# A change to a kernel

A Trainium2 kernel in raw Bass. Each change is traced through the code before it is run; then its result is given, and at the end why.

## The inputs

From the reference program:

~~~python
D_MODEL = 1024
BATCH = 1
SEQ = 512
DEPTH = 1
HEAD_DIM = 64
N_HEADS = 8
N_KV_HEADS = 2
GROUP = N_HEADS // N_KV_HEADS
WINDOW = 128
BLOCK = 128
ATTN_SCALE = HEAD_DIM ** -0.5
ATTN_WIDTH = N_HEADS * HEAD_DIM
KV_WIDTH = N_KV_HEADS * HEAD_DIM
CONV_GROUPS = 8
CONV_WIDTH = CONV_GROUPS * 64
CONV_K = 3
IN_WIDTH = ATTN_WIDTH + 2 * KV_WIDTH + 3 * CONV_WIDTH + 2 * D_MODEL
D_FF = 2816
FFN_CONV_K = 3
NORM_EPS = 1e-5
DEPTH_2 = 2
CHUNK = 64
MIX_WIDTH = D_MODEL
ATT_HEADS = 8
ATT_HEAD_DIM = 64
ATT_WIDTH = ATT_HEADS * ATT_HEAD_DIM
LEFT_CHUNKS = 8
BAND = (LEFT_CHUNKS + 1) * CHUNK
REL_CLIP = 256
RET_HEADS = 4
RET_HEAD_DIM = 128
RET_WIDTH = RET_HEADS * RET_HEAD_DIM
SPLIT_WIDTHS = (ATT_WIDTH, ATT_WIDTH, ATT_WIDTH, ATT_WIDTH,
                RET_WIDTH, RET_WIDTH, RET_WIDTH, RET_WIDTH)
IN_WIDTH_2 = sum(SPLIT_WIDTHS)
EPS = 1e-6
ROPE_BASE = 10000.0
NEG_INF = -1e30
_drawn_inputs = setup_inputs
def setup_inputs(seed=0):
    out = dict(first_inputs(seed))
    for name, value in second_inputs(seed + 1).items():
        if name != "x":
            out[name + "_2"] = value
    return out
def setup_inputs(seed=0):
    import zlib
    import numpy as np
    out = dict(_drawn_inputs(seed))
    spreads = {}
    factors = {'sinks': 7.599, 'ffn_norm': 2.922, 'rel_bias_2': 8.0, 'final_gain_2': 2.867}
    for name, (base, spread) in spreads.items():
        noise = np.random.default_rng([zlib.crc32(name.encode()), seed]).standard_normal(out[name].shape)
        drawn = base * np.exp(spread * noise) if base else spread * noise
        out[name] = __import__('jax').numpy.asarray(drawn.astype(out[name].dtype))
    for name, factor in factors.items():
        out[name] = (out[name] * factor).astype(out[name].dtype)
    return out
~~~

## The kernel

This version passes the check below. Parts that the changes do not touch are left out, as marked.

~~~python
import numpy as np
import concourse.bass as bass
from concourse import mybir
from contextlib import ExitStack
def block_then_hybrid_layers(
    nc, x, mix_norm, w_in, b_in, sinks, conv_w, w_attn_branch, w_conv_branch, w_out, ffn_norm, w_up,
    ffn_conv_w, w_down, final_norm, positions_2, norm_gain_2, w_in_2, w_out_2, rel_rev, final_gain_2,
    const_a, const_d, out,
):
    F32 = mybir.dt.float32
    F32R = mybir.dt.float32r
    I32 = mybir.dt.int32
    ALU = mybir.AluOpType
    ACT = mybir.ActivationFunctionType
    class Counter:
        def __init__(self, sem):
            self.sem, self.n = sem, 0
    class Line(Counter):
        def __init__(self, sem):
            super().__init__(sem)
            self.items, self.past = [], {}
        def put(self, ins, after, done, step):
# ... lines 23 to 27 left out
            self.past.update(need)
            if done is not None:
                done.n += step
            self.items.append(([(s.sem, v) for s, v in need.items()], ins, done, step))
            return (done, done.n) if done is not None else None
        def play(self, e):
            for waits, ins, done, step in self.items:
                for sem, val in waits:
                    e.wait_ge(sem, val)
                i = ins(e)
                if done is not None:
                    i.then_inc(done.sem, step)
    def flat(toks):
        if toks is None:
            return
        if isinstance(toks, tuple) and len(toks) == 2 and isinstance(toks[0], Counter):
            yield toks
            return
        for t in toks:
            yield from flat(t)
    ctx = ExitStack()
    with ctx:
        sem = lambda n: ctx.enter_context(nc.semaphore(n))
        PE, DV, AC, PO, SP = (Line(sem("s_" + n)) for n in ("pe", "dve", "act", "pool", "sp"))
        top = [(nc.sbuf_base + 31) // 32 * 32]
        limit = nc.sbuf_usable_end // 32 * 32
        def at(name, floats, off, dt=F32):
            assert off + 4 * floats <= limit, (name, off + 4 * floats, limit)
            return nc.alloc_sbuf_tensor_at(name, [128, floats], dt, offset=off)
        def sb(name, floats, dt=F32):
            off = top[0]
            top[0] += (4 * floats + 31) // 32 * 32
            return at(name, floats, off, dt)
        NRAW, NW = 5, 4
        RAW = sb("raw", NRAW * 1024)
        WHI = sb("whi", NW * 1024, F32R)
        WLO = sb("wlo", NW * 1024, F32R)
        H = sb("h", 4096)
        x0_off = top[0]
        X0H, X0L = sb("x0h", 4096, F32R), sb("x0l", 4096, F32R)
        x1_off = top[0]
        X1H, X1L = sb("x1h", 4096, F32R), sb("x1l", 4096, F32R)
        XTM = at("xtm", 4096, x1_off)
        RB = sb("rb", 512)
        CA = sb("ca", 456)
        ones_off = top[0]
        ONESR = sb("ones", 128, F32R)
        FOLD = at("fold", 128, ones_off)
        COLS = sb("cols", 288)
        STAT = sb("stat", 272)
        SMX = sb("smx", 64)
        ROT = sb("rot", 1024)
        DEC = sb("dec", 2048)
        TMP = sb("tmp", 3072)
        pool_off = top[0]
        def pool_plan(prefix, plan):
            off, got = pool_off, []
            for name, floats, dt in plan:
                got.append(at(prefix + name, floats, off, dt))
                off += (4 * floats + 31) // 32 * 32
            return got
        XMH, XML, PA, PTA, ZC, ROWS = pool_plan("a_", [
            ("xmh", 4096, F32R), ("xml", 4096, F32R), ("p", 1024, F32), ("pt", 2048, F32R),
            ("zc", 514 * 2 + 512 * 2, F32), ("rows", 384, F32)])
        RX = at("rx", 512, (pool_off + 4 * (4096 * 2 + 1024 + 2048 + 514 * 2 + 512 * 2 + 384) + 31) // 32 * 32)
        _, UB, CB = pool_plan("f_", [("sums", 2048, F32), ("u", 4 * 514, F32), ("c", 4 * 512, F32)])
        SETS, PB, PTB, S2, MB = pool_plan("b_", [
            ("sets", 8192, F32R), ("p", 2560, F32), ("pt", 2560, F32R),
            ("s2", 1024, F32), ("m", 1024, F32)])
        SUMS = at("sums", 1024, pool_off)
        SQ = at("sq", 1024, pool_off + 4 * 1024)
        NRM = at("nrm", 96, pool_off + 4 * 4096)
        RB2 = at("rb2", 512, x1_off + 4 * (4096 + 5 * 512))
        RC = at("rc", 512, x1_off + 4 * (4096 + 6 * 512))
        RS = at("rs", 512, x1_off + 4 * (4096 + 7 * 512))
        GAIN = at("gain", 1024, x0_off)
        OUTB = at("outb", 4096, x0_off + 4 * 4096)
        DIAG = at("diag", 1024, pool_off + 4 * 4608, F32R)
        YB = at("yb", 512, pool_off - 4 * 512)
        PS = [ctx.enter_context(nc.psum_tensor(f"ps{i}", [128, 512], F32)) for i in range(8)]
        bank_free = {i: [] for i in range(8)}
        def claim(bank):
            free, bank_free[bank] = bank_free[bank], None
            assert free is not None, bank
            return free
        ONES = ONESR[:, :].bitcast(F32)
        IDENT = CA[:, 0:128]
        MASKN = CA[:, 128:384]
        INVF = CA[:, 384:385]
        SGN = CA[:, 385:386]
        TWOPI = CA[:, 386:387]
        AHEAD = CA[:, 387:451]
        TURN = [part * 2.0 ** (-12 * i - 12) for i, part in enumerate((0x28B, 0xE60, 0xDB9, 0x391, 0x054))]
        def f32(ap):
            return ap.bitcast(F32)
        def act(o, i, func=ACT.Copy, scale=1.0, bias=None, accum=None, after=()):
            kw = {"scale": scale}
            if bias is not None:
                kw["bias"] = bias
            if accum is not None:
                kw["accum_out"] = accum
            return AC.put(lambda e: e.activation(o, i, func, **kw), after, AC, 1)
        def tt(o, a, b, op, after=(), on=DV):
            return on.put(lambda e: e.tensor_tensor(o, a, b, op), after, on, 1)
        def stt(o, a, s, b, op0, op1, after=()):
            return DV.put(lambda e: e.scalar_tensor_tensor(o, a, s, b, op0, op1), after, DV, 1)
        def ts(o, a, s1, s2, op0, op1=None, after=(), on=DV):
            if op1 is None:
                return on.put(lambda e: e.tensor_scalar(o, a, s1, None, op0), after, on, 1)
            return on.put(lambda e: e.tensor_scalar(o, a, s1, s2, op0, op1), after, on, 1)
        def copy(o, a, after=(), on=DV):
            return on.put(lambda e: e.tensor_copy(o, a), after, on, 1)
        def ttr(o, a, b, op0, op1, init, accum, after=()):
            return DV.put(lambda e: e.tensor_tensor_reduce(o, a, b, 1.0, init, op0, op1, accum), after, DV, 1)
        def blocks(o, i, after=()):
            return DV.put(lambda e: e.transpose(o, i), after, DV, 1)
        def add_up(o, i, after=()):
            return DV.put(lambda e: e.tensor_reduce(o, i, mybir.AxisListType.X, ALU.add), after, DV, 1)
        def memset(o, v, after=(), on=PO):
            return on.put(lambda e: e.memset(o, v), after, on, 1)
        def mm(o, l, r, start, stop, after=(), mark=False):
            return PE.put(lambda e: e.matmul(o, l, r, start=start, stop=stop), after, PE if mark else None, 1)
        def tr(o, i, ident, after=(), mark=False):
            return PE.put(lambda e: e.transpose(o, i, ident), after, PE if mark else None, 1)
        def dma(o, i, done, after=()):
            return SP.put(lambda e: e.dma_start(o, i), after, done, 16)
        agenda, step_no, n_prod = {}, [0], [0]
        def later(n, work):
            agenda.setdefault(step_no[0] + n, []).append(work)
        def begin(work):
            n = next(work, None)
            if n is not None:
                later(n, work)
        def step():
            step_no[0] += 1
            for work in agenda.pop(step_no[0], []):
                begin(work)
        def hook():
            n_prod[0] += 1
            if n_prod[0] % 8 == 0:
                step()
        def at_once(work):
            for _ in work:
                pass
        def halves_later(hi, lo, src, after, free=()):
            th = act(hi, src, after=[after, free])
            yield 1
            return th, tt(lo, src, f32(hi), ALU.subtract, after=[after, th, free])
        class Slots:
            def __init__(self, aps):
                self.aps, self.free, self.i = aps, [[] for _ in aps], -1
            def take(self):
                self.i += 1
                k = self.i % len(self.aps)
                free, self.free[k] = self.free[k], None
                assert free is not None
                return k, self.aps[k], free
        def cols(n, used=[0]):
            used[0] += n
            assert used[0] <= 272
            return STAT[:, used[0] - n:used[0]]
        plan = []
        def kview(w):
            return w.rearrange("(k p) c -> p k c", p=128)
        def plan_fm(w, m, k0=0, nk=8, on_pool=False):
            plan.append(([(0, nk, kview(w)[:, k0:k0 + nk, 128 * m:128 * m + 128])], nk, 128, on_pool))
        def plan_tm(w, k0, c0, nk, n):
            plan.append(([(0, nk, kview(w)[:, k0:k0 + nk, c0:c0 + n])], nk, n, False))
        raw_sems = [Counter(sem(f"s_raw{i}")) for i in range(NRAW)]
        class Stream:
            def __init__(self):
                self.n_dma = self.n_split = self.n_take = 0
                self.raw, self.lo_read, self.hi, self.lo, self.done = {}, {}, {}, {}, {}
            def load(self):
                i = self.n_dma
                if i >= len(plan):
                    return
                self.n_dma += 1
                parts, nk, nc_, _ = plan[i]
                base = 1024 * (i % NRAW)
                for k0, k1, src in parts:
                    dst = RAW[:, base + k0 * nc_:base + k1 * nc_].rearrange("p (k c) -> p k c", c=nc_)
                    self.raw[i] = dma(dst, src, raw_sems[i % NRAW], after=self.lo_read.get(i - NRAW, ()))
            def split(self):
                i = self.n_split
                if i >= len(plan):
                    return
                self.n_split += 1
                parts, nk, nc_, on_pool = plan[i]
                n = nk * nc_
                raw = RAW[:, 1024 * (i % NRAW):1024 * (i % NRAW) + n]
                hi = WHI[:, 1024 * (i % NW):1024 * (i % NW) + n]
                lo = WLO[:, 1024 * (i % NW):1024 * (i % NW) + n]
                free = self.done.get(i - NW, ())
                self.hi[i] = act(hi, raw, after=[self.raw[i], free])
                yield 1
                self.lo[i] = tt(lo, raw, f32(hi), ALU.subtract, after=[self.raw[i], free, self.hi[i]],
                                on=PO if on_pool else DV)
                self.lo_read[i] = self.lo[i]
                self.load()
            def take(self):
                i = self.n_take
                self.n_take += 1
                nk, nc_ = plan[i][1:3]
                b = 1024 * (i % NW)
                v = lambda t: t[:, b:b + nk * nc_].rearrange("p (k c) -> p k c", c=nc_)
                return i, v(WHI), v(WLO)
        W = Stream()
        def product(w, bank, ks, start, stop, last=False, by_k=False):
            i, wh, wl = w
            o = PS[bank][:, :]
# ... lines 239 to 253 left out
            def __init__(self, hi, lo):
                self.hi = hi[:, :].rearrange("p (k c) -> p k c", c=512)
                self.lo = lo[:, :].rearrange("p (k c) -> p k c", c=512)
                self.th, self.tl = {}, {}
            def ks(self, a, b, w0=0):
                return [(w0 + k - a, self, k) for k in range(a, b)]
# ... lines 260 to 262 left out
        T = Slots([TMP[:, 512 * i:512 * i + 512] for i in range(5)])
        def tiles(a):
            return a.rearrange("p (t c) -> p t c", c=128)
        def rsqrt_of(src, n, scale, eps, after, on=DV, c=None):
# ... lines 267 to 284 left out
        def make_diag(r, after):
            c = cols(8)
            rh, rl = c[:, 0:4], c[:, 4:8]
            t = copy(rh.bitcast(F32R), r, after=after)
            t = tt(rl, r, rh, ALU.subtract, after=t)
            for i, part in enumerate((rh, rl)):
                d = tiles(DIAG[:, 512 * i:512 * i + 512])
                t = tt(d, IDENT.unsqueeze(1).broadcast_to([128, 4, 128]), part.unsqueeze(2).broadcast_to([128, 4, 128]),
                       ALU.mult, after=[t, diag_free])
            return t
        def spread_rows(dst, tdiag, bank, free=()):
            mm(PS[bank][:, :], ONESR[:, :], DIAG[:, 0:512], True, False, after=[tdiag, t_ones, claim(bank)])
            tp = mm(PS[bank][:, :], ONESR[:, :], DIAG[:, 512:1024], False, True, mark=True)
            diag_free[:] = [tp]
            ta = act(dst, PS[bank][:, :], after=[tp, free])
            bank_free[bank] = [ta]
            return ta
        def token_sums(n, bank):
            turned = blocks(SQ[:, 0:512 * n], SUMS[:, 0:512 * n], after=[sums_tok[i] for i in range(n)])
            part = SUMS[:, 0:16 * n]
            t = add_up(part, SQ[:, 0:512 * n].rearrange("p (j b) -> p j b", b=32), after=turned)
            yield
            o = PS[bank][:, 0:16 * n]
            yield o, mm(o, FOLD[:, :], part, True, True, after=[t, va["fold"], claim(bank)], mark=True)
        def spread(dst, r, after):
            return blocks(dst.rearrange("p (j b) -> p j b", b=32), r.unsqueeze(2).broadcast_to([128, 16, 32]), after)
        def by_token(r, after):
            o = cols(4)
            for i in range(4):
                t = act(o[32 * i:32 * i + 32, :], r[32 * i:32 * i + 32, i::4], after=after)
            return o, t
        d_x = [Counter(sem(f"s_x{t}")) for t in range(4)]
        d_c = Counter(sem("s_c"))
        d_id = Counter(sem("s_id"))
        d_mix = Counter(sem("s_mix"))
        d_rows = Counter(sem("s_rows"))
        d_snk = Counter(sem("s_snk"))
        d_pos = Counter(sem("s_pos"))
        d_dec = Counter(sem("s_dec"))
        d_m = [Counter(sem(f"s_m{i}")) for i in range(2)]
        d_gain = Counter(sem("s_gain"))
        d_out = Counter(sem("s_out"))
        win, wab, wcb, wo, wup, wdn = w_in[0], w_attn_branch[0], w_conv_branch[0], w_out[0], w_up[0], w_down[0]
        for m in [4, 5, 0, 1, 2, 3]:
            plan_fm(win, m)
        for j in range(4):
            for m in (14 + j, 10 + j, 6 + j):
                plan_fm(win, m, on_pool=m % 2 == 0)
        for m in range(9):
            if m < 8:
                plan_fm(win, 18 + m)
                plan_fm(win, 26 + m)
            if m:
                c = slice(128 * (m - 1), 128 * m)
                plan.append(([(0, 4, kview(wab)[:, :, c]), (4, 8, kview(wcb)[:, :, c])], 8, 128, False))
        for m in range(8):
            plan_fm(wo, m)
        PARTS = [(0, 6), (6, 14), (14, 22)]
# ... lines 343 to 348 left out
        for l in range(2):
# ... lines 350 to 353 left out
            for m in order:
                if m == "v":
                    c0 = next(v_cols)
                    plan_tm(wi2, 0, c0, 4, 256)
                    plan_tm(wi2, 4, c0, 4, 256)
                else:
                    plan_fm(wi2, m)
# ... lines 361 to 363 left out
            else:
                for half in range(2):
                    for k0 in range(0, 8, 2):
                        plan_tm(wo2, k0, 512 * half, 2, 512)
        x2 = x[0].rearrange("(t p) c -> p t c", p=128)
        xt = XTM[:, :].rearrange("p (t c) -> p t c", c=1024)
        rows = [ROWS[:, 0:128], ROWS[:, 128:256], ROWS[:, 256:384]]
        t_ones = memset(ONES[:, :], 1.0)
        t_mix = dma(rows[0][0:8, :], mix_norm[0].rearrange("(a b) -> a b", b=128), d_mix)
        t_id = dma(CA[:, 0:128], const_a[:, 0:128], d_id)
        t_x = []
        for c in range(4):
            t_x.append(dma(xt[:, :, 256 * c:256 * c + 256], x2[:, :, 256 * c:256 * c + 256], d_x[c]))
            if c == 0:
                W.load()
        W.load()
        r0 = 0
        for vec, n in ((b_in, 34), (ffn_norm, 8), (final_norm, 8), (norm_gain_2, 16), (conv_w[0], 12)):
            vec = vec if len(vec.shape) == 1 else vec.rearrange("a b -> (a b)")
            t_rows = dma(rows[1][r0:r0 + n, :], vec.rearrange("(a b) -> a b", b=128), d_rows)
            r0 += n
        fc = ffn_conv_w[0].rearrange("a b -> (a b)").rearrange("(a b) -> a b", b=128)
        t_rows = dma(rows[1][r0:r0 + 4, :], fc[128:132, :], d_rows)
        t_rows = dma(rows[2], fc[0:128, :], d_rows)
        W.load()
        t_snk = dma(COLS[:, 264:272], bass.AP(tensor=sinks.tensor, offset=sinks.offset, ap=[[0, 128], [1, 8]]), d_snk)
        t_c = dma(CA[:, 128:451], const_a[:, 128:451], d_c)
        for _ in range(NRAW - 3):
            W.load()
        act(COLS[:, 280:281], ONES[:, 0:1], after=t_ones)
        MIX = lambda k: COLS[:, k:k + 1]
        BCOL = lambda m: COLS[:, 8 + m:9 + m]
        FFN = lambda k: COLS[:, 42 + k:43 + k]
        FIN = lambda k: COLS[:, 50 + k:51 + k]
        NG2 = lambda k: COLS[:, 66 + k:67 + k]
        CONV = lambda k, j: COLS[:, 74 + 4 * k + j:75 + 4 * k + j]
        QB = lambda j: COLS[:, 218 + j:219 + j]
        HB = lambda j: COLS[:, 222 + j:223 + j]
        FG = lambda k: COLS[:, 238 + k:239 + k]
        SINK, NSINK = COLS[:, 264:272], COLS[:, 272:280]
        def FCONV(k, f):
            i = 44 * k + f
            i = 90 + i if i < 128 else 86 + i - 128
            return COLS[:, i:i + 1]
        for _ in range(9):
            mm(PS[7][:, 0:128], ONES[:, :], ONES[:, :], True, True, after=t_ones)
        tv = tr(PS[0][:, 0:8], rows[0][0:8, :], IDENT[0:8, 0:8], after=[t_mix, t_id], mark=True)
        t_mix = copy(COLS[:, 0:8], PS[0][:, 0:8], after=tv)
        bank_free[0] = [t_mix]
        def vectors_to_columns():
            free = claim(7)
            for i, n, c0 in ((1, 82, 8), (2, 128, 90)):
                tv = tr(PS[7][:, c0:c0 + n], rows[i][0:n, :], IDENT[0:n, 0:n], after=[t_rows, t_id, free], mark=True)
            t = copy(COLS[:, 8:218], PS[7][:, 8:218], after=tv)
            bank_free[7] = [t]
            t = ts(COLS[:, 218:222], COLS[:, 8:12], -0.125, None, ALU.mult, after=t)
# ... lines 420 to 431 left out
            def rest():
                h_tok[k] = act(Hk(k), PS[bank][:, :], after=[X0.tl[k]])
                bank_free[bank] = [X0.tl[k], h_tok[k]]
# ... lines 435 to 461 left out
        rb = {}
        class Banks:
            def __init__(self, ids):
                self.ids, self.i = ids, -1
            def next(self):
                self.i += 1
                return self.ids[self.i % len(self.ids)]
        def scaled(bank, tok):
            k, t, free = T.take()
            a = tt(t, PS[bank][:, :], RB[:, :], ALU.mult, after=[tok, rb["rb"], free])
            bank_free[bank] = [a]
            return k, t, a
        def proj(evac):
            bank = banks.next()
            tok = product(W.take(), bank, X0.ks(0, 8), True, True, last=True)
            begin(evac(bank, tok))
            begin(W.split())
        def first_tiles(evacs, between, done=(), wait=0):
            toks = list(done)
            for i, work in enumerate(between):
                if i >= len(done):
                    b = banks.next()
                    toks.append((b, product(W.take(), b, X0.ks(0, 8), True, True, last=True, by_k=not toks)))
                begin(W.split())
                work()
            for (b, t), ev in zip(toks, evacs):
                if wait:
                    later(wait, ev(b, t))
                else:
                    begin(ev(b, t))
        def backwards(a):
            return tiles(a)[:, :, ::-1]
        def rows_of(e):
            return slice(64 * e, 64 * e + 64), slice(64 - 64 * e, 128 - 64 * e)
        QS = [X1H[:, 512 * h:512 * h + 512] for h in range(8)]
        KH = [X1L[:, 512 * g:512 * g + 512] for g in range(2)]
        KL = [X1L[:, 1024 + 512 * g:1536 + 512 * g] for g in range(2)]
        VV = X1L[:, 2048:3072].rearrange("p (g b c) -> p g b c", g=2, c=128)
# ... lines 500 to 535 left out
        def evac_k(bank, tok):
            k, t, a = scaled(bank, tok)
            yield 1
            qk_tok["k"] = yield from double_k(KH, KL, t, BCOL(4), [a, va["cols"]], t_xdead)
            T.free[k] = qk_tok["k"]
# ... lines 541 to 559 left out
        def evac_q(j):
            def go(bank, tok):
                k, t, free = T.take()
                a = stt(t, PS[bank][:, :], -0.125, RB[:, :], ALU.mult, ALU.mult, after=[tok, rb["rb"], free])
                bank_free[bank] = [a]
                yield 1
                toks = yield from stack_q(QS[2 * j:2 * j + 2], t, QB(j), [a, va["cols"]], t_xdead)
                qk_tok[2 * j], qk_tok[2 * j + 1] = toks
                T.free[k] = toks
            return go
# ... lines 570 to 654 left out
        def conv_taps(c, z, w, after, free):
            t1 = act(c, z[:, 2:514], scale=w[2], after=[after, free])
            yield 1
            t2 = stt(c, z[:, 1:513], w[1], c, ALU.mult, ALU.add, after=[after, t1])
            return [t1, stt(c, z[:, 0:512], w[0], c, ALU.mult, ALU.add, after=t2)]
        def evac_cx(j):
            def go(bank, tok):
                k, t, a = scaled(bank, tok)
                yield 1
                kz, z, free = zs.take()
                conv["z"] = kz, z, act(z[:, 2:514], t, ACT.Identity, bias=BCOL(14 + j), after=[a, free])
                T.free[k] = [conv["z"][2]]
            return go
# ... lines 668 to 679 left out
        def evac_cb(j):
            def go(bank, tok):
                k, t, a = scaled(bank, tok)
                kc, c, tc = conv["c"]
                a = stt(t, t, BCOL(6 + j), c, ALU.add, ALU.mult, after=[a, tc])
                ccs.free[kc] = [a]
                yield 1
                XM.th[4 + j], XM.tl[4 + j] = yield from halves_later(XM.hi[:, 4 + j, :], XM.lo[:, 4 + j, :], t, a)
                T.free[k] = [XM.th[4 + j], XM.tl[4 + j]]
            return go
        va = {}
        def norm_a():
            va["cols"] = vectors_to_columns()
            r, t = rsqrt_of(ss, 4, 1.0 / 1024, 1e-5, t_sq)
            va["diag"] = make_diag(r, t)
            for rest in rests.values():
                rest()
            begin(W.split())
        def spread_a():
            rb["rb"] = spread_rows(RB[:, :], va["diag"], 7)
            t = tt(FOLD[:, 0:32], IDENT[:, 0:32], IDENT[:, 32:64], ALU.add, after=rb["rb"])
            for i in (64, 96):
                t = tt(FOLD[:, 0:32], FOLD[:, 0:32], IDENT[:, i:i + 32], ALU.add, after=t)
            va["fold"] = [copy(FOLD[:, i:i + 32], FOLD[:, 0:32], after=t) for i in (32, 64, 96)]
        banks = Banks([3, 5, 1, 2, 0])
        first_tiles([evac_k, evac_v, evac_q(0)], [norm_a, lambda: None, spread_a], [(0, tok0)])
        banks = Banks([1, 2, 0])
        for j in range(1, 4):
            proj(evac_q(j))
            if j == 2:
                for i, (n, g) in enumerate((n, g) for n in range(4) for g in range(2)):
                    later(3 + 4 * i, unit_a(g, n))
        for j in range(4):
            for ev in (evac_cx, evac_cc, evac_cb):
                proj(ev(j))
        rot = {}
        def rotary_turns():
            R_ = [DEC[:, 0:512], DEC[:, 512:1024], DEC[:, 1024:1536], ROT[:, 512:1024],
                  DEC[:, 1536:2048], TMP[:, 2560:3072], RX[:, :], ROT[:, 0:512]]
            p = lambda o, a, s1, s2, op0, op1=None, after=(): ts(o, a, s1, s2, op0, op1, after=after, on=PO)
            b = lambda o, a, c, op, after=(): tt(o, a, c, op, after=after, on=PO)
            t_pos = dma(R_[0].bitcast(I32), bass.AP(tensor=positions_2.tensor, offset=positions_2.offset,
                                                     ap=[[0, 128], [1, 512]]), d_pos)
            t = copy(R_[1], R_[0].bitcast(I32), after=t_pos, on=PO)
            t = p(R_[0], R_[1], INVF, None, ALU.mult, after=[t, t_c])
            t = p(R_[1], R_[0], 4097.0, None, ALU.mult, after=t)
            t = b(R_[2], R_[1], R_[0], ALU.subtract, after=t)
            t = b(R_[1], R_[1], R_[2], ALU.subtract, after=t)
            t = b(R_[2], R_[0], R_[1], ALU.subtract, after=t)
            t = memset(R_[3], 0.0, after=t)
            magic = 12582912.0
            def whole(dst, tok):
                tok = p(R_[6], dst, magic, -magic, ALU.add, ALU.add, after=tok)
                return b(dst, dst, R_[6], ALU.subtract, after=tok)
            for a, n in ((R_[1], 5), (R_[2], 4)):
                for i in range(n):
                    t = p(R_[4], a, TURN[i], None, ALU.mult, after=t)
                    t = copy(R_[5].bitcast(I32), R_[4], after=t, on=PO)
                    t = copy(R_[6], R_[5].bitcast(I32), after=t, on=PO)
                    t = b(R_[4], R_[4], R_[6], ALU.subtract, after=t)
                    t = b(R_[3], R_[3], R_[4], ALU.add, after=t)
                    t = whole(R_[3], t)
            t = p(R_[7], R_[3], 0.25, None, ALU.add, after=t)
            rot["turns"] = whole(R_[7], t)
        def rotary_sines():
            c = act(ROT[:, 0:512], ROT[:, 0:512], ACT.Sin, scale=TWOPI, after=[rot["turns"], t_c])
            rot["tok"] = [c, act(ROT[:, 512:1024], ROT[:, 512:1024], ACT.Sin, scale=SGN, after=rot["turns"])]
        rotary_turns()
        ths = Slots([ZC[:, 512 * i:512 * i + 512] for i in range(4)])
        for f in ths.free:
            f.extend([conv["c"][2], ccs.free[1]])
        gates = []
        def evac_gate(j):
            def go(bank, tok):
                k, t, a = scaled(bank, tok)
                yield 1
                kk, th, free = ths.take()
                gates.append((kk, th, act(th, t, ACT.Tanh, scale=0.5, bias=HB(j), after=[a, free, ccs.free])))
                T.free[k] = [gates[-1][2]]
            return go
        def merge(m, ba, bc, tok_a, tok_c):
            (ka, tha, t_a), (kc, thc, t_cg) = gates.pop(0), gates.pop(0)
            k1, t1, f1 = T.take()
            k2, t2, f2 = T.take()
            u1 = stt(t1, tha, 1.0, PS[ba][:, :], ALU.add, ALU.mult, after=[tok_a, t_a, f1])
            u2 = stt(t2, thc, 1.0, PS[bc][:, :], ALU.add, ALU.mult, after=[tok_c, t_cg, f2])
            bank_free[ba], bank_free[bc] = [u1], [u2]
            ths.free[ka], ths.free[kc] = [u1], [u2]
            u3 = tt(t1, t1, t2, ALU.add, after=[u1, u2])
            T.free[k2] = [u3]
            yield 1
            X1.th[m], X1.tl[m] = yield from halves_later(X1.hi[:, m, :], X1.lo[:, m, :], t1, u3, att_done)
            T.free[k1] = [X1.th[m], X1.tl[m]]
        def merge_tile(m):
            ba, bc = banks.next(), banks.next()
            w = W.take()
            tok_a = product(w, ba, XM.ks(0, 4), True, True)
            tok_c = product(w, bc, XM.ks(4, 8, 4), True, True, last=True)
            begin(merge(m, ba, bc, tok_a, tok_c))
            begin(W.split())
# ... lines 780 to 830 left out
        def norm_steps(eps, n=1, wait=1, rb2_free=None):
            st = {}
            def go():
                sums = token_sums(n, 7)
                next(sums)
                yield wait
                o, tok = next(sums)
                r, t = rsqrt_of(o, 16 * n, 1.0 / 1024, eps, tok, c=NRM[:, 0:48 * n])
                bank_free[7] = [t]
                rb["rb"] = spread(RB[:, :], r[:, 16 * n - 16:16 * n], [t, rb["rb"]])
                if eps != 1e-5 or n == 2:
                    st["r"] = by_token(r[:, 16 * n - 16:16 * n], t)
                if n == 2:
                    t2 = spread(RB2[:, :], r[:, 0:16], t)
                    for k in range(8):
                        t = tt(Hk(k), Hk(k), RB2[:, :], ALU.mult, after=[t2, h_read[k]], on=PO)
                        h_tok[k] = ts(Hk(k), Hk(k), FIN(k), None, ALU.mult, after=t, on=PO)
                    rb2_free.append(t)
            return st, [lambda: begin(go()), lambda: None]
# ... lines 850 to 854 left out
        def evac_up(f, slot):
            def go(bank, tok):
# ... lines 857 to 863 left out
                if f < 22:
# ... lines 865 to 869 left out
                    T.free[kt] = [t2]
                    ff[f] = (kc, c, t2)
                else:
                    while f - 22 not in ff:
# ... lines 874 to 882 left out
        for pi, (a, b) in enumerate(PARTS):
# ... lines 884 to 886 left out
            if pi == 0:
                first_tiles(evs[:2], norm_steps(1e-5)[1])
                evs = evs[2:]
                rot["dec"] = dma(DEC[:, :], const_d, d_dec, after=rot["turns"])
            for ev in evs:
                proj(ev)
            lastp = pi == 2
            out_tiles(b - a, 1, FG if lastp else None, [None, FIN] if lastp else [], 3)
            down_done[0] = [W.done[W.n_take - 1]]
            if pi == 1:
                rotary_sines()
        sets = [SETS[:, 0:3072], SETS[:, 3072:6144]]
        qk_free = [[], []]
        s2s = Slots([S2[:, 0:512], S2[:, 512:1024]])
        pbs = Slots([PB[:, 0:1280], PB[:, 1280:2560]])
        ptbs = Slots([PTB[:, :]])
        ybs = Slots([YB[:, :]])
        ms = Slots([MB[:, 0:512], MB[:, 512:1024]])
        PO_T = [0, 128, 384, 768]
        PT_K = [0, 512, 1024, 896]
        def layer_b(l):
            nonlocal banks
            tok_k, tok_q, tok_v, tok_s2, bias_of = {}, {}, {}, {}, {}
            X1.th.clear()
            X1.tl.clear()
            slot_free, q_read, v_read = {s: [] for s in range(4, 8)}, {}, {}
            banks = Banks([0, 1, 2])
            def load_bias(i):
                k, o, free = ms.take()
                src = bass.AP(tensor=rel_rev.tensor, offset=rel_rev.offset + (8 * l + i) * 640, ap=[[1, 128], [1, 512]])
                t = dma(o, src, d_m[k], after=free)
                a = ts(o[:, 0:448], o[:, 0:448], -1.0, None, ALU.mult, after=t, on=PO)
                bias_of[i] = k, o, [a, tt(o[:, 448:512], AHEAD, o[:, 448:512], ALU.subtract, after=[t, t_c], on=PO)]
            load_bias(0)
            load_bias(1)
            st, steps = norm_steps(1e-5, 2, 3, slot_free[5]) if l == 0 else norm_steps(1e-6)
            def views(s):
                z = sets[s % 2]
                f = lambda a, n: z[:, a:a + n]
                if s < 4:
                    return {"kh": [f(0, 512), f(512, 512)], "kl": [f(1024, 512), f(1536, 512)],
                            "q": [f(2048, 512), f(2560, 512)]}
                return {"kh": f(0, 512), "kl": f(512, 512), "qh": f(1024, 512), "ql": f(1536, 512)}
            def v_at(j, t):
                if j == 3:
                    z = SETS[:, 0:6144].rearrange("p (s c) -> p s c", c=3072)
                    return z[:, :, 2048 + 256 * t:2304 + 256 * t]
                z = X1H[:, 2048:4096] if j == 1 else SETS[:, 6144:8192]
                return z[:, 512 * t:512 * t + 512].rearrange("p (s c) -> p s c", c=256)
            def ev_k(s):
                def go(bank, tok):
                    k, t, a = scaled(bank, tok)
                    yield 1
                    v = views(s)
                    tok_k[s] = yield from double_k(v["kh"], v["kl"], t, None, a, qk_free[s % 2])
                    T.free[k] = tok_k[s]
                return go
            def ev_q(s):
                def go(bank, tok):
                    k, t, free = T.take()
                    a = stt(backwards(t), tiles(PS[bank][:, :]), -0.125, tiles(RB[:, :]), ALU.mult, ALU.mult,
                            after=[tok, rb["rb"], free])
                    bank_free[bank] = [a]
                    yield 1
                    tok_q[s] = yield from stack_q(views(s)["q"], t, None, a, qk_free[s % 2])
                    T.free[k] = tok_q[s]
                return go
# ... lines 954 to 1023 left out
            def head(i, rest=2):
# ... lines 1025 to 1027 left out
                def score(t, o, free):
                    qs = v["q"][e][:, 128 * t:128 * t + 128]
                    n = 128 * (t + 1)
                    mm(o, qs, v["kh"][e][:, 0:n], True, False, after=[tok_k[s][e], tok_q[s][e], free])
                    return mm(o, qs, v["kl"][e][:, 0:n], False, True, mark=True)
                outs = {3: PS[3][:, :], 0: PS[4][:, 0:128], 2: PS[4][:, 128:512], 1: PS[3][:, 0:256]}
                tp3 = score(3, outs[3], claim(3))
                free = claim(4)
                score(0, outs[0], free)
                tp2 = score(2, outs[2], free)
                yield 1
                km, bias, t_bias = bias_of[i]
                ks, sm, sfree = smx.take()
                mn, rs, rd = (sm[:, 4 * j:4 * j + 4] for j in range(3))
                kp, pb, pfree = pbs.take()
                p = {t: pb[:, PO_T[t]:PO_T[t] + 128 * (t + 1)] for t in range(4)}
                def biased(t, tp):
                    return ttr(p[t], outs[t], bias[:, 512 - 128 * (t + 1):512], ALU.add, ALU.min, 3e38, mn[:, t:t + 1],
                               after=[tp, t_bias, pfree, sfree])
                def soft(t, tok):
                    return act(p[t], p[t], ACT.Exp, scale=-1.0, bias=mn[:, t:t + 1], accum=rs[:, t:t + 1], after=tok)
                tm = {3: biased(3, tp3)}
                bank_free[3] = [tm[3]]
                tm[0], tm[2] = biased(0, tp2), biased(2, tp2)
                bank_free[4] = [tm[2]]
                yield 1
                tp1 = score(1, outs[1], claim(3))
                if e == 1:
                    qk_free[s % 2] = q_read[s] = [tp1]
                for t in (3, 0, 2):
                    te = soft(t, tm[t])
                yield 1
                tm[1] = biased(1, tp1)
                bank_free[3] = [tm[1]]
                ms.free[km] = [tm[1]]
                if i < 6:
                    load_bias(i + 2)
                yield 1
                te = soft(1, tm[1])
                yield 1
                t_rd = DV.put(lambda g: g.reciprocal(rd, rs), te, DV, 1)
                t_p = {t: act(p[t], p[t], scale=rd[:, t:t + 1], after=t_rd) for t in range(4)}
                smx.free[ks] = [t_p[3]]
                yield rest
                def turn(kt, bank, c0, free):
                    for t in range(kt, 4):
                        tp = tr(PS[bank][:, c0 + 128 * (t - kt):c0 + 128 * (t - kt) + 128],
                                p[t][:, 128 * kt:128 * kt + 128], IDENT, after=[t_p[t], free], mark=t == 3)
                    return tp
                t0 = turn(0, 5, 0, claim(5))
                free = claim(6)
                turn(1, 6, 0, free)
                t1 = turn(3, 6, 384, free)
                yield 1
                _, pt, tfree = ptbs.take()
                hi, lo = pt[:, 0:1280], pt[:, 1280:2560]
                th = [act(hi[:, 512 * j:512 * j + 512], PS[5 + j][:, :], after=[(t0, t1)[j], tfree]) for j in range(2)]
                yield 1
                tl = [tt(lo[:, 512 * j:512 * j + 512], PS[5 + j][:, :], f32(hi[:, 512 * j:512 * j + 512]),
                         ALU.subtract, after=[th[j], tfree]) for j in range(2)]
                bank_free[5], bank_free[6] = [tl[0]], [tl[1]]
                yield 1
                tp = turn(2, 5, 0, claim(5))
                pbs.free[kp] = [tp]
                yield 1
                th.append(act(hi[:, 1024:1280], PS[5][:, 0:256], after=tp))
                yield 1
                tl.append(tt(lo[:, 1024:1280], PS[5][:, 0:256], f32(hi[:, 1024:1280]), ALU.subtract, after=th[2]))
                bank_free[5] = [tl[2]]
                yield 1
                o, free = PS[7], claim(7)
                for kt in range(4):
                    n = 512 - 128 * kt
                    vk = v_at(s // 2, kt)[:, s % 2, 128 * e:128 * e + 128]
                    mm(o[:, 128 * kt:512], vk, hi[:, PT_K[kt]:PT_K[kt] + n], kt == 0, False, after=[tok_v[s // 2], th, free])
                    tp = mm(o[:, 128 * kt:512], vk, lo[:, PT_K[kt]:PT_K[kt] + n], False, kt == 3, after=tl, mark=kt == 3)
                ptbs.free[0] = [tp]
                if e == 1:
                    v_read[s] = [tp]
                    if s in (2, 3):
                        for free in slot_free.values():
                            free.append(tp)
                yield 1
                k, t, free = T.take()
                t1 = act(t[r, :], o[q, :], after=[tp, free])
                yield 1
                if e == 0:
                    _, _, yfree = ybs.take()
                    y_half[s] = yfree
                else:
                    yfree = y_half[s]
                t2 = tt(backwards(YB[r, :]), tiles(o[r, :]), tiles(t[r, :]), ALU.add, after=[t1, yfree])
                bank_free[7] = [t2]
                T.free[k] = [t2]
                if e == 1:
                    k3, s2, ts2 = tok_s2[s]
                    k, t, free = T.take()
                    t3 = tt(t, YB[:, :], s2, ALU.mult, after=[t2, ts2, free])
                    ybs.free[0] = [t3]
                    s2s.free[k3] = [t3]
                    yield 1
                    X1.th[s], X1.tl[s] = yield from halves_later(X1.hi[:, s, :], X1.lo[:, s, :], t, t3)
                    T.free[k] = [X1.th[s], X1.tl[s]]
            y_half, rk_tok, rq_tok = {}, {}, {}
            def ret(i):
                s = 4 + i
                v = views(s)
                def score(kt, bank, c0, free):
                    n = 512 - 128 * kt
                    o = PS[bank][:, c0:c0 + n]
                    kk, q = slice(128 * kt, 128 * kt + 128), slice(128 * kt, 512)
                    mm(o, v["kh"][:, kk], v["qh"][:, q], True, False, after=[rk_tok[s], rq_tok[s], free])
                    mm(o, v["kh"][:, kk], v["ql"][:, q], False, False)
                    return o, mm(o, v["kl"][:, kk], v["qh"][:, q], False, True, mark=True)
                def decay(kt, o, tp):
                    a0, n = PT_K[kt], 512 - 128 * kt
                    return tt(pb[:, a0:a0 + n], o, DEC[:, 512 * i:512 * i + n], ALU.mult, after=[tp, rot["dec"], pfree])
                o0, tp0 = score(0, 3, 0, claim(3))
                free = claim(4)
                o1, _ = score(1, 4, 0, free)
                o3, tp3 = score(3, 4, 384, free)
                yield 1
                kp, pb, pfree = pbs.take()
                t0 = decay(0, o0, tp0)
                bank_free[3] = [t0]
                t1 = decay(1, o1, tp3)
                t3 = decay(3, o3, tp3)
# ... lines 1155 to 1215 left out
            def h_turn(k):
                free = claim(6)
                for t in range(4):
                    tp = tr(PS[6][:, 128 * t:128 * t + 128], H[:, 512 * k + 128 * t:512 * k + 128 * t + 128], IDENT,
                            after=[h_tok[k], free], mark=t == 3)
                yield 1
                h_tok[k] = act(Hk(k), PS[6][:, :], after=[tp, h_read[k]])
                bank_free[6] = [h_tok[k]]
# ... lines 1224 to 1262 left out
        def out_half(t, bank, tok):
# ... lines 1264 to 1270 left out
            o_tok[t] = b
        def out_mm(bank, t, k, kk, w, start, stop, mark, a=0, b=512):
            i, wh, wl = w
            xh, xl = X1.hi[:, k, 128 * t:128 * t + 128], X1.lo[:, k, 128 * t:128 * t + 128]
# ... lines 1275 to 1341 left out
        with nc.Block() as block:
            @block.sync
            def _(e):
                SP.play(e)
                e.wait_ge(t_done[0].sem, t_done[1])
            @block.scalar
            def _(e):
                AC.play(e)
            @block.vector
            def _(e):
                DV.play(e)
            @block.gpsimd
            def _(e):
                PO.play(e)
            @block.tensor
            def _(e):
                PE.play(e)
_INS = ["x", "mix_norm", "w_in", "b_in", "sinks", "conv_w", "w_attn_branch", "w_conv_branch", "w_out", "ffn_norm",
        "w_up", "ffn_conv_w", "w_down", "final_norm", "positions_2", "norm_gain_2", "w_in_2", "w_out_2",
        "rel_bias_2", "final_gain_2"]
def _constants():
# ... lines 1363 to 1368 left out
    a[:, 384] = np.tile(freq, 2)
# ... lines 1370 to 1376 left out
def kernel(**inputs):
# ... lines 1378 to 1381 left out
    def give(name, a):
        arrays[f"in_{name}_dram"] = a
        args.append(nc.dram_tensor(f"in_{name}_dram", a.shape, mybir.dt.from_np(a.dtype), kind="ExternalInput").ap())
# ... lines 1385 to 1393 left out
    args.append(nc.dram_tensor("out_0_dram", (1, 512, 1024), mybir.dt.float32, kind="ExternalOutput").ap())
# ... lines 1395 to 1398 left out
~~~

## The check

Each version is built for the chip and then run in the instruction-level simulator with its race detector on. The run must end, and the outputs must be finite and agree with the reference within bounds. A version can fail by a data race, a semaphore race, a deadlock, NaN or inf, wrong values, a read of memory that it has not written, or a refusal by the build. The simulator fills memory that was never written with NaN and refuses most reads of bytes that still belong to an earlier tile.

## Change 1, to the kernel above

~~~diff
--- before.py
+++ after.py
@@ -58,7 +58,7 @@
             off = top[0]
             top[0] += (4 * floats + 31) // 32 * 32
             return at(name, floats, off, dt)
-        NRAW, NW = 5, 4
+        NRAW, NW = 3, 4
         RAW = sb("raw", NRAW * 1024)
         WHI = sb("whi", NW * 1024, F32R)
         WLO = sb("wlo", NW * 1024, F32R)
@@ -69,7 +69,7 @@
         X1H, X1L = sb("x1h", 4096, F32R), sb("x1l", 4096, F32R)
         XTM = at("xtm", 4096, x1_off)
         RB = sb("rb", 512)
-        CA = sb("ca", 456)
+        CA = sb("ca", 200)
         ones_off = top[0]
         ONESR = sb("ones", 128, F32R)
         FOLD = at("fold", 128, ones_off)
@@ -86,14 +86,15 @@
                 got.append(at(prefix + name, floats, off, dt))
                 off += (4 * floats + 31) // 32 * 32
             return got
-        XMH, XML, PA, PTA, ZC, ROWS = pool_plan("a_", [
+        XMH, XML, PA, PTA, ZC, ROWS, RX, MASK = pool_plan("a_", [
             ("xmh", 4096, F32R), ("xml", 4096, F32R), ("p", 1024, F32), ("pt", 2048, F32R),
-            ("zc", 514 * 2 + 512 * 2, F32), ("rows", 384, F32)])
-        RX = at("rx", 512, (pool_off + 4 * (4096 * 2 + 1024 + 2048 + 514 * 2 + 512 * 2 + 384) + 31) // 32 * 32)
+            ("zc", 514 * 2 + 512 * 2, F32), ("rows", 384, F32),
+            ("rx", 512, F32), ("mask", 256, F32)])
         _, UB, CB = pool_plan("f_", [("sums", 2048, F32), ("u", 4 * 514, F32), ("c", 4 * 512, F32)])
-        SETS, PB, PTB, S2, MB = pool_plan("b_", [
+        SETS, PB, PTB, S2, MB, PD, PX = pool_plan("b_", [
             ("sets", 8192, F32R), ("p", 2560, F32), ("pt", 2560, F32R),
-            ("s2", 1024, F32), ("m", 1024, F32)])
+            ("s2", 1024, F32), ("m", 512, F32), ("pd", 1280, F32), ("px", 1280, F32)])
+        MB2 = at("mb2", 512, x1_off + 4 * (4096 + 4 * 512))
         SUMS = at("sums", 1024, pool_off)
         SQ = at("sq", 1024, pool_off + 4 * 1024)
         NRM = at("nrm", 96, pool_off + 4 * 4096)
@@ -112,11 +113,11 @@
             return free
         ONES = ONESR[:, :].bitcast(F32)
         IDENT = CA[:, 0:128]
-        MASKN = CA[:, 128:384]
-        INVF = CA[:, 384:385]
-        SGN = CA[:, 385:386]
-        TWOPI = CA[:, 386:387]
-        AHEAD = CA[:, 387:451]
+        MASKN = MASK[:, :]
+        INVF = CA[:, 128:129]
+        SGN = CA[:, 129:130]
+        TWOPI = CA[:, 130:131]
+        AHEAD = CA[:, 131:195]
         TURN = [part * 2.0 ** (-12 * i - 12) for i, part in enumerate((0x28B, 0xE60, 0xDB9, 0x391, 0x054))]
         def f32(ap):
             return ap.bitcast(F32)
@@ -323,6 +324,7 @@
         d_dec = Counter(sem("s_dec"))
         d_m = [Counter(sem(f"s_m{i}")) for i in range(2)]
         d_gain = Counter(sem("s_gain"))
+        d_px = Counter(sem("s_px"))
         d_out = Counter(sem("s_out"))
         win, wab, wcb, wo, wup, wdn = w_in[0], w_attn_branch[0], w_conv_branch[0], w_out[0], w_up[0], w_down[0]
         for m in [4, 5, 0, 1, 2, 3]:
@@ -387,7 +389,8 @@
         t_rows = dma(rows[2], fc[0:128, :], d_rows)
         W.load()
         t_snk = dma(COLS[:, 264:272], bass.AP(tensor=sinks.tensor, offset=sinks.offset, ap=[[0, 128], [1, 8]]), d_snk)
-        t_c = dma(CA[:, 128:451], const_a[:, 128:451], d_c)
+        dma(MASKN, const_a[:, 128:384], d_c)
+        t_c = dma(CA[:, 128:195], const_a[:, 384:451], d_c)
         for _ in range(NRAW - 3):
             W.load()
         act(COLS[:, 280:281], ONES[:, 0:1], after=t_ones)
@@ -697,10 +700,6 @@
             begin(W.split())
         def spread_a():
             rb["rb"] = spread_rows(RB[:, :], va["diag"], 7)
-            t = tt(FOLD[:, 0:32], IDENT[:, 0:32], IDENT[:, 32:64], ALU.add, after=rb["rb"])
-            for i in (64, 96):
-                t = tt(FOLD[:, 0:32], FOLD[:, 0:32], IDENT[:, i:i + 32], ALU.add, after=t)
-            va["fold"] = [copy(FOLD[:, i:i + 32], FOLD[:, 0:32], after=t) for i in (32, 64, 96)]
         banks = Banks([3, 5, 1, 2, 0])
         first_tiles([evac_k, evac_v, evac_q(0)], [norm_a, lambda: None, spread_a], [(0, tok0)])
         banks = Banks([1, 2, 0])
@@ -744,6 +743,10 @@
         def rotary_sines():
             c = act(ROT[:, 0:512], ROT[:, 0:512], ACT.Sin, scale=TWOPI, after=[rot["turns"], t_c])
             rot["tok"] = [c, act(ROT[:, 512:1024], ROT[:, 512:1024], ACT.Sin, scale=SGN, after=rot["turns"])]
+        t = tt(FOLD[:, 0:32], IDENT[:, 0:32], IDENT[:, 32:64], ALU.add, after=rb["rb"])
+        for i in (64, 96):
+            t = tt(FOLD[:, 0:32], FOLD[:, 0:32], IDENT[:, i:i + 32], ALU.add, after=t)
+        va["fold"] = [copy(FOLD[:, i:i + 32], FOLD[:, 0:32], after=t) for i in (32, 64, 96)]
         rotary_turns()
         ths = Slots([ZC[:, 512 * i:512 * i + 512] for i in range(4)])
         for f in ths.free:
@@ -901,9 +904,11 @@
         pbs = Slots([PB[:, 0:1280], PB[:, 1280:2560]])
         ptbs = Slots([PTB[:, :]])
         ybs = Slots([YB[:, :]])
-        ms = Slots([MB[:, 0:512], MB[:, 512:1024]])
+        ms = Slots([MB[:, :], MB2[:, :]])
         PO_T = [0, 128, 384, 768]
         PT_K = [0, 512, 1024, 896]
+        AT_K = [0, 4, 7, 9]
+        pd_free, px_free = [[]], [[]]
         def layer_b(l):
             nonlocal banks
             tok_k, tok_q, tok_v, tok_s2, bias_of = {}, {}, {}, {}, {}
@@ -1069,38 +1074,32 @@
                 t_p = {t: act(p[t], p[t], scale=rd[:, t:t + 1], after=t_rd) for t in range(4)}
                 smx.free[ks] = [t_p[3]]
                 yield rest
-                def turn(kt, bank, c0, free):
-                    for t in range(kt, 4):
-                        tp = tr(PS[bank][:, c0 + 128 * (t - kt):c0 + 128 * (t - kt) + 128],
-                                p[t][:, 128 * kt:128 * kt + 128], IDENT, after=[t_p[t], free], mark=t == 3)
-                    return tp
-                t0 = turn(0, 5, 0, claim(5))
-                free = claim(6)
-                turn(1, 6, 0, free)
-                t1 = turn(3, 6, 384, free)
-                yield 1
+                pd = PD[:, :].rearrange("p (i x c) -> p x i c", i=4, c=32)
+                for t, k0, k1, x0, x1, dx in ((0, 0, 1, 0, 1, 1), (1, 0, 2, 1, 5, 3), (2, 0, 2, 2, 6, 3), (2, 2, 3, 7, 8, 1),
+                                              (3, 0, 2, 3, 7, 3), (3, 2, 4, 8, 10, 1)):
+                    tb = blocks(pd[:, x0:x1:dx, :, :], p[t][:, 128 * k0:128 * k1].rearrange("p (k i c) -> p k i c", i=4, c=32),
+                                after=[t_p[t], pd_free[0]])
+                pbs.free[kp] = [tb]
+                for j in range(4):
+                    for d in range(4):
+                        t_px = dma(PX[32 * d:32 * d + 32, 320 * j:320 * j + 320], PD[32 * j:32 * j + 32, 320 * d:320 * d + 320],
+                                   d_px, after=[tb, px_free[0]])
+                pd_free[0] = [t_px]
+                yield 3
                 _, pt, tfree = ptbs.take()
                 hi, lo = pt[:, 0:1280], pt[:, 1280:2560]
-                th = [act(hi[:, 512 * j:512 * j + 512], PS[5 + j][:, :], after=[(t0, t1)[j], tfree]) for j in range(2)]
-                yield 1
-                tl = [tt(lo[:, 512 * j:512 * j + 512], PS[5 + j][:, :], f32(hi[:, 512 * j:512 * j + 512]),
-                         ALU.subtract, after=[th[j], tfree]) for j in range(2)]
-                bank_free[5], bank_free[6] = [tl[0]], [tl[1]]
-                yield 1
-                tp = turn(2, 5, 0, claim(5))
-                pbs.free[kp] = [tp]
-                yield 1
-                th.append(act(hi[:, 1024:1280], PS[5][:, 0:256], after=tp))
-                yield 1
-                tl.append(tt(lo[:, 1024:1280], PS[5][:, 0:256], f32(hi[:, 1024:1280]), ALU.subtract, after=th[2]))
-                bank_free[5] = [tl[2]]
-                yield 1
+                th = act(hi, PX[:, :], after=[t_px, tfree])
+                yield 1
+                tl = tt(lo, PX[:, :], f32(hi), ALU.subtract, after=[t_px, th, tfree])
+                px_free[0] = [th, tl]
+                yield 2
                 o, free = PS[7], claim(7)
+                by_q = lambda a, x0, x1: a.rearrange("p (q x) -> p q x", q=4)[:, :, 32 * x0:32 * x1]
                 for kt in range(4):
-                    n = 512 - 128 * kt
                     vk = v_at(s // 2, kt)[:, s % 2, 128 * e:128 * e + 128]
-                    mm(o[:, 128 * kt:512], vk, hi[:, PT_K[kt]:PT_K[kt] + n], kt == 0, False, after=[tok_v[s // 2], th, free])
-                    tp = mm(o[:, 128 * kt:512], vk, lo[:, PT_K[kt]:PT_K[kt] + n], False, kt == 3, after=tl, mark=kt == 3)
+                    x0, x1 = AT_K[kt], AT_K[kt] + 4 - kt
+                    mm(by_q(o[:, :], kt, 4), vk, by_q(hi, x0, x1), kt == 0, False, after=[tok_v[s // 2], th, free])
+                    tp = mm(by_q(o[:, :], kt, 4), vk, by_q(lo, x0, x1), False, kt == 3, after=tl, mark=kt == 3)
                 ptbs.free[0] = [tp]
                 if e == 1:
                     v_read[s] = [tp]
@@ -1116,7 +1115,9 @@
                     y_half[s] = yfree
                 else:
                     yfree = y_half[s]
-                t2 = tt(backwards(YB[r, :]), tiles(o[r, :]), tiles(t[r, :]), ALU.add, after=[t1, yfree])
+                q4 = lambda a: a.rearrange("p (q t c) -> p q t c", q=4, t=4)
+                y = YB[r, :].rearrange("p (t q c) -> p q t c", q=4, t=4)[:, ::-1, :, ::-1]
+                t2 = tt(y, q4(o[r, :]), q4(t[r, :]), ALU.add, after=[t1, yfree])
                 bank_free[7] = [t2]
                 T.free[k] = [t2]
                 if e == 1:
~~~

### Trace

1. The diff, in order.
- `NRAW` 5 to 3: RAW ring, `raw_sems`, `range(NRAW - 3)`.
- `CA` 456 to 200 floats. Pool plan `a_` gains `rx` and `mask`. Plan `b_` has `m` 512, `pd` 1280, `px` 1280.
- `MB2` sits at `x1_off + 4 * (4096 + 4 * 512)`.
- `MASKN`, `INVF`, `SGN`, `TWOPI`, `AHEAD` move, and the `d_c` load becomes two DMAs.
- New semaphore `d_px`.
- The FOLD build moves after the projections.
- `ms` becomes `[MB, MB2]`. `AT_K`, `pd_free` and `px_free` are new.
- `head`: PE transposes through banks 5 and 6 become DVE blocks plus 16 DMAs. The PV matmuls and the YB write use q-major order.

2. Ring of three. Three `W.load()` calls precede the now empty loop. Load i is emitted by split i-3 after `self.lo_read[i - 3]` is set, so load 3 waits on `lo[0]`, and `lo` itself waits on `hi`. Split i needs `self.raw[i]`, so at most two splits may be pending when a third begins. In `first_tiles`, the `done` entry and `norm_a` begin two with no product between them, and the third follows a product. The first splits are in left-out lines; nothing printed shows a missing key.

3. Space, in floats. Fixed part: 3072+4096+4096+4096+8192+8192+512+200+128+288+272+64+1024+2048+3072 = 39352. Plan `b_`: 8192+2560+2560+1024+512+1280+1280 = 17408. The total is 56760 floats, 227040 bytes above the base. Before, it was 41656+15360 = 57016 floats, 228064 bytes. It is 1024 bytes smaller, so it fits where the old one did.

4. Constants. The second DMA copies 67 columns, 384 to 450, into `CA[:, 128:195]`. INVF is column 128, SGN 129, TWOPI 130, AHEAD 131 to 194: right. Both DMAs increment `d_c`, and `t_c` asks for 32, which includes the mask. RX starts at float 13704 of the pool, as before after rounding. MASK is 14216 to 14472. S2 (13312 to 14336) and MB (14336 to 14848) overlap it, but layer-b writes follow layer-a attention by many weight loads that waited on later DVE results. Closed.

5. FOLD aliases ONES. The last printed PE read of ONESR is in `spread_rows`, and `rb["rb"]` follows it. The move only delays the overwrite, and `va["fold"]` is first read in `token_sums`, later. Closed.

6. Block transposes. PD is viewed as (i, x, c) with x = 10. Slices: t=0 gives x 0; t=1 gives 1, 4; t=2 gives 2, 5 and 7; t=3 gives 3, 6 and 8, 9. With `AT_K = [0, 4, 7, 9]`, x = AT_K[kt] + t - kt gives the same ten places. Each operand has three free dimensions of equal shape, fp32 in SBUF. The Trainium skill gives VectorE transposes as 32×32 blocks, so partition 32j+c holds key c and the free index holds query a. The result is not one 128×128 transpose, and the DMAs must finish it.

7. The DMAs. `PX[32d.., 320j..] <- PD[32j.., 320d..]` takes key block d to partitions 32d and places query block j in the free dimension. For j=1, d=2, partitions 64 to 95 of PX columns 320 to 639 receive PD partitions 32 to 63, columns 640 to 959. All 16 pairs cover PX. `t_px` waits for the total, 256 for the first head and 512 for the next, so no partial count is trusted. The next batch waits on `px_free`, whose readers had waited on `t_px`.

8. Is `px_free` set in time? DMAs are put at step D, `th` at D+3, `tl` at D+4. The old single `ptbs` slot was held for five steps and asserted free, so heads are spaced at least five apart: D+5 follows D+4. Closed.

9. Matmuls. For kt=1, output columns 32 to 127 of each 128-wide q group match x 4 to 6, which are t 1 to 3. kt=0 starts on all 512 columns and later ones accumulate on subsets. For kt=3, 4×32 = 128 columns. The YB view reverses q and c: 32(3-q)+(31-c) = 127-(32q+c), the old reversal. Values are right.

10. MB2: which bytes? X1L floats 2048 to 2560, which is `X1.lo[:, 4, :]`. Inside a layer, `ret(0)` presumably writes slot 4 (partly left out). `slot_free[4]` gains the `tp` of head 7, which follows that head's last bias read through `tm[1]`. That side is covered if the left-out write uses it.

11. The other side: who used slot 4 before `load_bias(1)`? `ms` is created with empty free lists, so at l = 0 `t = dma(o, src, d_m[k], after=free)` has no wait at all. It is emitted at the top of `layer_b(0)`, right after the FFN part (14, 22). That part has 8 features. X0 feeds the up products, while plan `f_` occupies the XM region, so X1 is what remains to hold the eight FFN tiles. The last down product then reads slot 4's lo half. `out_tiles` is left out.

12. Does SP order close it? The newest weight load emitted waits on `lo`, whose split waits on `W.done` four tiles back. A split begun after the last product emits only its `hi` and yields; its load comes at the next step. If that step has not come, the latest SP wait covers the next-to-last product only. `load_bias(1)` is then issued while the PE may still read slot 4 for the last one. Only left-out code, such as `out_tiles`, could still close this. The old MB at pool float 14336 was outside every earlier buffer and needed no such wait.

13. The same recurs at l = 1. `ms.free` of MB2 holds only the old `tm[1]`, while slot 4 has since been written by retention and read by the output product. `down_done` guards X1 feature writes, not this DMA.

14. Ranking. The most exposed access is the unguarded bias DMA into `X1.lo` slot 4 against the last down product, first met at the start of `layer_b(0)`. The transpose path, space and semaphores hold. Certainty is limited by `out_tiles` and `product`. The forecast is a data race on MB2.

Verdict before the run: it fails with a data race (chance of passing: 36 in 100).

### Result

The version failed with a data race.

~~~text
RaceCondition: Single-core race (core 0)
WRITE(mb2_86) without proper synchronization with prior op READ(x1l_56) which is PE instruction #2972, but this WRITE is only synchronized with PE instructions through #2959. The current op is SDMA packets on HWDGE queue of SP (qSPDynamicHW) engines 0,1,2,3,4,5,6,7,8,9,10,11,12,13,14,15 (#151 on engine 0).
Prior Instruction I-9481 :  PE Matmult out=[dt.float32@ps5_set:[[512, 128], [1, 512]]] in=[dt.float32r@x1l_56_set+2048:[[4096, 128], [1, 512]], dt.float32r@whi_50_set+1536:[[4096, 128], [1, 128]]] start_tensor_calc=False stop_tensor_calc=False tile_size=(128, 128) tile_position=(0, 0) 
Current Instruction I-373 :  SP DMACopy out=[dt.float32@mb2_86_set:[[512, 128], [1, 512]]] in=[dt.float32@in_rel_bias_2_dram_set+640:[[1, 128], [1, 512]]] queue=qSPDynamicHW mode=Copy oob_is_err=True cce_op=AluOpType.bypass single_packet=False ant_dge_precooked=True  update:S[s_m1]+=16
~~~

## Trying a fix

Steps 11 to 13 found it: `WRITE(mb2_86)` signals `s_m1` and its source is `in_rel_bias_2_dram_set+640`, so it is `load_bias(1)` at l = 0; the reader, PE #2972 at `x1l_56_set+2048`, exceeds the ordered #2959. Slot 1 of `ms` must receive the last product's token at each layer's start, which also covers step 13.

~~~diff
--- before.py
+++ after.py
@@ -923,4 +923,5 @@
                 a = ts(o[:, 0:448], o[:, 0:448], -1.0, None, ALU.mult, after=t, on=PO)
                 bias_of[i] = k, o, [a, tt(o[:, 448:512], AHEAD, o[:, 448:512], ALU.subtract, after=[t, t_c], on=PO)]
+            ms.free[1].append(W.done[W.n_take - 1])
             load_bias(0)
             load_bias(1)
~~~

Each layer takes eight bias slots, so `load_bias(1)` always gets slot 1 and waits for the last product, after which no earlier read of `X1.lo` slot 4 is open. The wait names an earlier-emitted matmul, so it closes no cycle, and no space is added. What remains is the left-out code: `W.done` must be set at both layer starts, and retention's write to slot 4 must honour `slot_free`. The untested transpose path could also hide a fault; passing is likely. Chance of passing: 80 in 100.

The patched version passed the check.

The run confirms that waiting for the last product closes the race; the patched version was not run on a chip. It cures the fault. The wait stands in SP's line, so in each layer the second bias load and every DMA put on SP after it are held until that product is done. The append serves both layers, and no run tested the wait at l = 1 alone. `load_bias(0)` also starts with an empty list over part of `MASK`; the check found no race there.

## Why change 1 failed

The deciding rule, which the message itself states, is that a write must be ordered after the earlier read of the same bytes. An empty free list orders nothing by itself. Before the change, both bias halves had bytes that no matmul operand shared. A chip can be harmed too: the Trainium skill's "Trainium Architecture — The Big Picture" says that engines synchronize only through semaphores, so bias bytes could replace an operand before the matmul reads it.

The trace in hindsight. Steps 11 and 12 decided it: the empty `ms` list, then SP's newest wait falling short of the last product. The message bears out step 11's inference that the FFN tiles lie in X1, and shows that nothing in left-out code closed the gap that step 12 left open. Steps 2 and 10 to 13 leaned on left-out lines, and step 4's mask ordering was asserted rather than traced. Step 13's race at l = 1 stays unproven: no run showed it, since the first race ended the failing run. The patched version takes the added wait in each layer and passed.

To carry over. When a buffer is moved onto bytes that another phase uses, check that its first write, and its first write in each later phase, is ordered after the last earlier reads and writes of those bytes, for example by a token in the slot's free list or by a wait already taken on the issuing queue; an empty list orders nothing by itself.
